# A change to a kernel

A Trainium2 kernel in raw Bass. Each change is traced through the code before it is run; then its result is given, and at the end why.

## The inputs

From the reference program:

~~~python
D_MODEL = 1024
BATCH = 1
SEQ = 512
DEPTH = 1
GRID_W = 64
CTX_LEN = 256
DA_HEADS = 4
DA_HEAD_DIM = 64
DA_V_DIM = 2 * DA_HEAD_DIM
DA_WIDTH = DA_HEADS * DA_V_DIM
HG_HEADS = 4
HG_HEAD_DIM = 128
HG_WIDTH = HG_HEADS * HG_HEAD_DIM
MIX_WIDTH = DA_WIDTH + HG_WIDTH
IN_WIDTH = 3 * DA_WIDTH + 5 * HG_WIDTH
SPLITS = (DA_WIDTH, 2 * DA_WIDTH, 3 * DA_WIDTH, 3 * DA_WIDTH + HG_WIDTH,
          3 * DA_WIDTH + 2 * HG_WIDTH, 3 * DA_WIDTH + 3 * HG_WIDTH, 3 * DA_WIDTH + 4 * HG_WIDTH)
CTX_KV_END = 3 * DA_WIDTH + 3 * HG_WIDTH
CTX_SPLITS = (DA_WIDTH, 2 * DA_WIDTH, 2 * DA_WIDTH + HG_WIDTH, 2 * DA_WIDTH + 2 * HG_WIDTH)
CHUNK = 64
Q_BLOCK = 128
N_EXPERTS = 16
CAPACITY_FACTOR = 2
EXPERT_FF = 1024
ROPE_THETA = 10000.0
NORM_EPS = 1e-6
N_MIXERS = 3
N_LAYERS_A = len(range(0, DEPTH, N_MIXERS))
N_LAYERS_B = len(range(1, DEPTH, N_MIXERS))
N_LAYERS_C = len(range(2, DEPTH, N_MIXERS))
RMS_EPS = 1e-6
D_FF = 4 * D_MODEL
CONV_W = 4
GDN_DK = 128
GDN_DV = 128
def setup_inputs(seed=0):
    out = dict(first_inputs(seed))
    for name, value in second_inputs(seed + 1).items():
        if name != "x":
            out[name + "_2"] = value
    return out
def setup_inputs(seed=0):
    import zlib
    import numpy as np
    out = dict(_drawn_inputs(seed))
    spreads = {}
    factors = {'norm_post_ffn': 3.047,
     'norm_mix_g_2': 3.326,
     'norm_mlp_g_2': 11.962,
     'gdn_o_norm_g_2': 18.12,
     'final_norm_g_2': 7.689}
    for name, (base, spread) in spreads.items():
        noise = np.random.default_rng([zlib.crc32(name.encode()), seed]).standard_normal(out[name].shape)
        drawn = base * np.exp(spread * noise) if base else spread * noise
        out[name] = jnp.asarray(drawn.astype(out[name].dtype))
    for name, factor in factors.items():
        out[name] = (out[name] * factor).astype(out[name].dtype)
    return out
~~~

## The kernel

This version passes the check below. Parts that the changes do not touch are left out, as marked.

~~~python
import math
import numpy as np
import concourse.bass as bass
import concourse.mybir as mybir
F32 = mybir.dt.float32
F32R = mybir.dt.float32r
U8 = mybir.dt.uint8
ALU = mybir.AluOpType
ACT = mybir.ActivationFunctionType
AX = mybir.AxisListType
P = 128
D = 1024
KD = D // P
T = 512
TC = 256
TT = T // P
CT = TC // P
TA = T + TC
AT = TA // P
COLS = 512
GRID_W = 64
HEADS = 4
# ... lines 23 to 29 left out
GH = 8
# ... lines 31 to 49 left out
    after = (i[:, None] > i[None, :]).astype(np.float32)
# ... lines 51 to 86 left out
    m.after = m.table[:, 3 * P:4 * P]
# ... lines 88 to 107 left out
    m.eps = place("eps", [P, 1], at)
# ... lines 109 to 112 left out
    def arena(name, shape, kb, dtype=F32):
        size = int(np.prod(shape[1:])) * (1 if dtype == U8 else 4)
        assert kb * KB + size <= 122 * KB + 0, name
        return place(name, shape, work + int(kb * KB), dtype)
# ... lines 117 to 120 left out
    m.arena, m.scratch, m.small = arena, scratch, small
    m.bank = nc.alloc_psum_tensor("bank", [P, 8, COLS], F32)
# ... lines 123 to 153 left out
def stream(eng, m, I, first, last, freed=None):
# ... lines 155 to 170 left out
        mm = pe.matmul(out, x, y, start=(start and i == 0), stop=(stop and i == 2))
    return mm
def chain(eng, sem):
    count = [0]
    def link(ins):
        count[0] += 1
        ins.then_inc(sem, 1)
        eng.wait_ge(sem, count[0])
# ... lines 179 to 189 left out
def modulation(nc, m, I):
# ... lines 191 to 198 left out
    ss = m.arena("ss1", [P, AT], 86)
    sd = m.arena("sd1", [P, AT], 86.125)
    rstd = m.arena("rstd1", [P, AT], 86.25)
    bank = m.bank
# ... lines 203 to 211 left out
    silu_ready = m.sem("silu_ready")
# ... lines 213 to 215 left out
    with nc.Block() as block:
        @block.sync
        def _(sp):
            spans = [("c", V_C), ("norm_pre_mix", V_PREMIX), ("norm_pre_ffn", V_PREFFN),
                     ("norm_mix_g_2", V_MIX2), ("norm_mlp_g_2", V_MLP2), ("b_ada", V_BADA)]
            for name, at in spans:
                src = I[name].rearrange("o (k p) -> (o k) p", p=P)
                sp.dma_start(rows[at:at + src.shape[0], :], src).then_inc(rows_in, 16)
# ... lines 224 to 234 left out
        def _(pool):
            pool.memset(m.eps[:, :], EPS).then_inc(consts_set, 1)
# ... lines 237 to 240 left out
        def _(pe):
# ... lines 242 to 245 left out
            pe.wait_ge(silu_ready, 1)
# ... lines 247 to 250 left out
        def _(act):
            act.wait_ge(vecs_ready, 1)
            act.activation(sig[:, :], m.vecs[:, V_C:V_C + 16], ACT.Sigmoid).then_inc(sig_ready, 1)
            for t in range(AT):
                act.wait_ge(x_in[0 if t < CT else 1], 16)
                act.activation(junk[:, t % 2, :], x[:, t, :], ACT.Square, accum_out=ss[:, t:t + 1]).then_inc(squares, 1)
# ... lines 257 to 260 left out
            act.activation(sd[:, :], ss[:, :], ACT.Sqrt, bias=m.eps[:, :], scale=1.0 / D).then_inc(roots, 1)
        @block.vector
        def _(dve):
            link = chain(dve, dve_step)
# ... lines 265 to 268 left out
            dve.tensor_tensor(sc[:, :, :].rearrange("p k s -> p s k"),
                              m.vecs[:, V_C:V_C + 16].rearrange("p (s k) -> p s k", s=2),
                              sig[:, :].rearrange("p (s k) -> p s k", s=2), ALU.mult).then_inc(silu_ready, 1)
# ... lines 272 to 280 left out
def hidden_transposed(nc, m, I):
    bank, hT, xn = m.bank, m.hT, m.xn1
# ... lines 283 to 285 left out
    with nc.Block() as block:
# ... lines 287 to 298 left out
        def _(dve):
            for k in range(KD):
                dve.wait_ge(turned, k + 1)
                dve.tensor_scalar(hT[:, k, TC:TA], bank[:, 2 * (k % 4), :], m.a1[:, k, 0:1], m.mod[:, k, 0:1],
                                  ALU.mult, ALU.add).then_inc(lat_out, 1)
        @block.scalar
        def _(act):
            for k in range(KD):
                act.wait_ge(turned, k + 1)
                act.activation(hT[:, k, 0:TC], bank[:, 2 * (k % 4) + 1, 0:TC], ACT.Identity,
                               scale=m.a1[:, k, 1:2], bias=m.mod[:, k, 1:2]).then_inc(ctx_out, 1)
def project_in(nc, m, I):
    bank = m.bank
# ... lines 312 to 317 left out
    for s, (name, major, ctx) in enumerate((("qT", 1, 0), ("kT", 1, 1), ("v", 0, 1), ("zf", 1, 1), ("zb", 1, 1),
                                            ("hv", 0, 1), ("hqT", 1, 0), ("hg", 0, 0))):
        dst = m.proj[name]
# ... lines 321 to 411 left out
def rotary(nc, m, I):
    bank, q, k = m.bank, m.proj["qT"], m.proj["kT"]
# ... lines 414 to 424 left out
    with nc.Block() as block:
# ... lines 426 to 440 left out
        def _(dve):
# ... lines 442 to 445 left out
            dve.tensor_reduce(le[:, 0:2], lp[:, :, :], AX.X, ALU.add).then_inc(lam_step, 1)
            for u, x in enumerate(units):
# ... lines 448 to 451 left out
                dve.tensor_tensor(x, x, tmp[:, u % 2, :], ALU.add)
# ... lines 453 to 455 left out
            dve.tensor_scalar(m.neg_lam[:, :], m.neg_lam[:, :], -LAMBDA_INIT, None, ALU.add)
# ... lines 457 to 460 left out
def attention(nc, m, I):
    bank, q, k, v, out = m.bank, m.proj["qT"], m.proj["kT"], m.proj["v"], m.mix_da
    HALF = TA // 2
    SCALE = HD ** -0.5
    units = [(h, t) for h in range(HEADS) for t in range(TT)]
# ... lines 466 to 483 left out
    with nc.Block() as block:
        @block.tensor
        def _(pe):
            for n in range(-1, N + 2):
                if n + 1 < N:
                    h, t = units[n + 1]
                    for i in range(2):
                        r = slice(HD * i, HD * (i + 1))
# ... lines 492 to 514 left out
        def _(act):
            def exp_of(n, i):
# ... lines 517 to 519 left out
                act.activation(e[:, n % 2, i, :].rearrange("p (a n) -> p a n", a=2), bank[:, 2 * i:2 * i + 2, 0:HALF],
                               ACT.Exp, bias=nb[:, n, i:i + 1], scale=SCALE,
                               accum_out=rs[:, n, i:i + 1]).then_inc(exp_ready, 1)
            for n in range(-1, N + 2):
                if n + 1 < N:
                    exp_of(n + 1, 0)
                if 0 <= n < N:
# ... lines 527 to 529 left out
                    act.activation(a2[:, :], e[:, n % 2, 1, :], ACT.Copy, scale=rl[:, n, 1:2]).then_inc(second_ready, 1)
# ... lines 531 to 543 left out
        def _(dve):
            def bias_of(n, i):
                dve.wait_ge(scores_ready, 2 * n + i + 1)
                dve.tensor_reduce(mx[:, n, i:i + 1], bank[:, 2 * i:2 * i + 2, 0:HALF], AX.XY, ALU.max).then_inc(max_ready, 1)
                dve.wait_ge(max_ready, 2 * n + i + 1)
                dve.tensor_scalar(nb[:, n, i:i + 1], mx[:, n, i:i + 1], -SCALE, None, ALU.mult).then_inc(bias_ready, 1)
            for n in range(-1, N):
                if n + 1 < N:
                    bias_of(n + 1, 0)
                if n >= 0:
                    dve.wait_ge(exp_ready, 2 * n + 2)
                    dve.reciprocal(ri[:, n, :], rs[:, n, :]).then_inc(inv_ready, 1)
# ... lines 556 to 559 left out
                if n >= 0:
# ... lines 561 to 563 left out
                    dve.scalar_tensor_tensor(out=a[:, n % 2, :], in0=e[:, n % 2, 0, :], scalar=ri[:, n, 0:1], in1=a2[:, :],
                                             op0=ALU.mult, op1=ALU.add).then_inc(diff_ready, 1)
def forget_gates(nc, m, I):
# ... lines 567 to 580 left out
    bank = m.bank
    with nc.Block() as block:
# ... lines 583 to 609 left out
        def _(dve):
            dve.tensor_copy(scb[:, :, :], m.silu_c[:, :, 0:1].to_broadcast([P, KD, P])).then_inc(wide_ready, 1)
            dve.tensor_tensor(diff[:, :], m.vecs[:, V_LB:V_LB + 8], m.vecs[:, V_LB + 8:V_LB + 16], ALU.subtract).then_inc(diff_ready, 1)
            dve.wait_ge(sig_ready, 1)
            dve.tensor_scalar(rest[:, :], lb[:, :], -1.0, 1.0, ALU.mult, ALU.add).then_inc(lb_step, 1)
            dve.wait_ge(lb_step, 1)
            for d in range(2):
                dve.wait_ge(sig_ready, 2 + d)
                for h in range(HEADS):
                    n = HEADS * d + h
                    dve.tensor_scalar(z[d][:, h, :], z[d][:, h, :], rest[:, n:n + 1], lb[:, n:n + 1], ALU.mult, ALU.add)
            link = chain(dve, rest_step)
            dve.wait_ge(gates_in, 4 * 16)
            for half, (gate, b, slabs) in enumerate(((m.gate1, 0, 2), (m.gate2, 2, 8))):
                dve.wait_ge(rest_done, slabs)
                link(dve.tensor_tensor(gate[:, :], bank[:, b:b + 2, :].rearrange("p a n -> p (a n)"), gb[:, half, :], ALU.add))
                dve.tensor_tensor(gate[:, :], gate[:, :], gp[:, half, :], ALU.mult)
            link(add_bias(dve, m, bank[:, 4, 0:32], 1))
            dve.scalar_tensor_tensor(out=m.a2[:, :], in0=m.mod[:, 24:32, 0], scalar=1.0,
                                     in1=m.vecs[:, V_PREFFN:V_PREFFN + KD], op0=ALU.add, op1=ALU.mult)
def recurrence(nc, m, I, d):
    bank, q, hv = m.bank, m.proj["hqT"], m.proj["hv"]
    reach, other = (m.proj["zf"], m.proj["zb"]) if d == 0 else (m.proj["zb"], m.proj["zf"])
    k = m.arena(f"hk{d}", [P, HEADS, TA], 0)
    left = m.arena(f"left{d}", [P, HEADS, TA], 12)
    scores = m.scores
    X = m.arena(f"hX{d}", [P, 2, HEADS, T], 92)
    ends = m.arena(f"ends{d}", [P, HEADS, AT], 118.5 + d * 0.25)
    kT = m.arena(f"hkT{d}", [P, AT, COLS], 12)
    S = m.states[d]
# ... lines 640 to 648 left out
    def total(t, L, half):
        at = L - 1 if d == 0 else 0
        v = halves(t, L)[:, :, half, at:at + 1]
        return v.to_broadcast([P, v.shape[1], L])
# ... lines 653 to 659 left out
    with nc.Block() as block:
        @block.gpsimd
        def _(pool):
# ... lines 663 to 665 left out
            for l, L in enumerate(LEVELS):
# ... lines 667 to 671 left out
                x = X[:, r % 2].rearrange("p h (n two l) -> p h n two l", two=2, l=L)
                for h in range(HEADS):
                    ins = pool.tensor_tensor(x[:, h, :, kh, :], lat_halves(k, L, TC)[:, h, :, kh, :],
# ... lines 675 to 684 left out
        def _(dve):
            dve.tensor_scalar(k[:, :, :], reach[:, :, :], -1.0, 1.0, ALU.mult, ALU.add).then_inc(k_ready, 1)
            if diag:
                dve.wait_ge(k_ready, 1)
                dve.tensor_tensor(X[:, 0], k[:, :, TC:TA], other[:, :, TC:TA], ALU.subtract).then_inc(diag_ready, 1)
                dve.wait_ge(diag_ready, 1)
                dve.tensor_scalar(X[:, 0], X[:, 0], 1.0, None, ALU.add).then_inc(diag_ready, 1)
            def read(r):
# ... lines 693 to 695 left out
                for h in range(HEADS):
                    src = bank[:, 4 * (r % 2) + h, :].rearrange("p (c t) -> p c t", c=TT)
                    dst = scores[:, h, :].rearrange("p (c t) -> p c t", c=TT)
                    if r < diag:
                        ins = dve.tensor_tensor(dst, src, m.ident.unsqueeze(1).to_broadcast([P, TT, P]), ALU.mult)
                    else:
                        mask = m.masks[:, nL * d + r - diag, :].unsqueeze(1).to_broadcast([P, TT, P])
                        ins = dve.copy_predicated(dst, mask, src)
                ins.then_inc(read_out, 1)
            for l, L in enumerate(LEVELS):
# ... lines 706 to 710 left out
                x = X[:, r % 2].rearrange("p h (n two l) -> p h n two l", two=2, l=L)
# ... lines 712 to 715 left out
                dve.wait_ge(left_grown, l + 1)
                dve.wait_ge(q_side, l + 1)
                dve.tensor_tensor(halves(reach, L)[:, :, qh, :], halves(reach, L)[:, :, qh, :],
                                  total(reach, L, kh), ALU.mult).then_inc(reach_grown, 1)
            read(rounds - 1)
            dve.wait_ge(reach_grown, nL)
            at = P - 1 if d == 0 else 0
            dve.tensor_copy(ends[:, :, :], reach[:, :, :].rearrange("p h (c t) -> p h c t", t=P)[:, :, :, at]).then_inc(ends_kept, 1)
            dve.wait_ge(ends_kept, 1)
            dve.tensor_tensor(reach[:, :, TC:TA], reach[:, :, TC:TA], q[:, :, :], ALU.mult).then_inc(q_last, 1)
            for j, c in enumerate(order):
                dve.wait_ge(gain, j + 1)
                if j == 0:
                    dve.tensor_copy(S[:, 0], bank[:, j, :]).then_inc(state, 1)
                    continue
                dve.wait_ge(state, j)
                for h in range(HEADS):
                    cut = slice(h * P, (h + 1) * P)
                    ins = dve.scalar_tensor_tensor(out=S[:, j, cut], in0=S[:, j - 1, cut], scalar=ends[:, h, c:c + 1],
                                                   in1=bank[:, j, cut], op0=ALU.mult, op1=ALU.add)
                ins.then_inc(state, 1)
        @block.tensor
        def _(pe):
            for r in range(rounds):
                if r < diag:
                    pe.wait_ge(diag_ready, 2)
                else:
                    pe.wait_ge(q_side, r - diag + 1)
                    pe.wait_ge(k_side, r - diag + 1)
                if r >= 2:
                    pe.wait_ge(read_out, r - 1)
                for h in range(HEADS):
                    for c in range(TT):
                        cut = slice(c * P, (c + 1) * P)
                        x = X[:, r % 2, h, cut]
                        mm = pe.matmul(bank[:, 4 * (r % 2) + h, cut], x, q[:, h, cut] if r < diag else x,
                                       start=True, stop=True)
                mm.then_inc(product, 1)
            pe.wait_ge(k_last, 1)
            pe.wait_ge(read_out, rounds)
            for c in range(AT):
                for h in range(HEADS):
                    mm = pe.transpose(bank[:, c, h * P:(h + 1) * P], k[:, h, c * P:(c + 1) * P], m.ident)
                mm.then_inc(k_turned, 1)
            for j, c in enumerate(order):
                pe.wait_ge(kT_ready, AT)
                for h in range(HEADS):
                    cut = slice(h * P, (h + 1) * P)
                    mm = pe.matmul(bank[:, j, cut], kT[:, c, cut], hv[:, c, cut], start=True, stop=True)
                mm.then_inc(gain, 1)
        @block.scalar
        def _(act):
            for c in range(AT):
                act.wait_ge(k_turned, c + 1)
                act.activation(kT[:, c, :], bank[:, c, :], ACT.Copy).then_inc(kT_ready, 1)
def recurrence_forward(nc, m, I):
    recurrence(nc, m, I, 0)
def recurrence_backward(nc, m, I):
    recurrence(nc, m, I, 1)
def mix_outputs(nc, m, I):
    bank, hv, hg, da = m.bank, m.proj["hv"], m.proj["hg"], m.mix_da
# ... lines 777 to 783 stand in the diff
    rstd = m.arena("mix_rstd", [P, 2, nu], 121)
    w_in = m.sem("mix_w_in")
    w_ready = m.sem("mix_w_ready")
    o_ready = m.sem("mix_o_ready")
    squared = m.sem("mix_squared")
    summed = m.sem("mix_summed")
    rooted = m.sem("mix_rooted")
    rstd_ready = m.sem("mix_rstd_ready")
    silu_ready = m.sem("mix_silu_ready")
# ... lines 793 to 800 stand in the diff
            sp.dma_start(w[:, 0, :], I["da_subln"].partition_broadcast(P)).then_inc(w_in, 16)
            sp.dma_start(w[:, 1, :], I["hg_norm"].partition_broadcast(P)).then_inc(w_in, 16)
            sp.wait_ge(w_in, 32)
        @block.tensor
        def _(pe):
            for c in range(TT):
                lat = slice(TC + c * P, TC + (c + 1) * P)
                for h in range(HEADS):
                    cut = slice(h * P, (h + 1) * P)
# ... lines 810 to 844 stand in the diff
    out = [m.sem(f"{tag}_out{i}") for i in range(2)]
    with nc.Block() as block:
        if loads is not None:
            @block.sync
            def _(sp):
                loads(sp)
        @block.tensor
        def _(pe):
            for k, tiles in enumerate(sources):
                for t, src in enumerate(tiles):
                    mm = pe.transpose(bank[:, k, t * P:(t + 1) * P], src, m.ident)
                mm.then_inc(turned, 1)
        @block.scalar
        def _(act):
            for k in range(0, KD, 2):
                act.wait_ge(turned, k + 1)
                if scale is None:
                    act.activation(dst[:, k, :], bank[:, k, :], ACT.Copy).then_inc(out[0], 1)
                elif shift is None:
                    act.activation(dst[:, k, :], bank[:, k, :], ACT.Copy, scale=scale[:, k:k + 1]).then_inc(out[0], 1)
                else:
                    act.activation(dst[:, k, :], bank[:, k, :], ACT.Identity, scale=scale[:, k:k + 1],
                                   bias=shift[:, k:k + 1]).then_inc(out[0], 1)
        @block.vector
        def _(dve):
            for k in range(1, KD, 2):
                dve.wait_ge(turned, k + 1)
                if scale is None:
                    dve.tensor_copy(dst[:, k, :], bank[:, k, :]).then_inc(out[1], 1)
                elif shift is None:
                    dve.tensor_scalar(dst[:, k, :], bank[:, k, :], scale[:, k:k + 1], None, ALU.mult).then_inc(out[1], 1)
                else:
                    dve.tensor_scalar(dst[:, k, :], bank[:, k, :], scale[:, k:k + 1], shift[:, k:k + 1],
                                      ALU.mult, ALU.add).then_inc(out[1], 1)
def rows_of(t, k):
    return [t[:, i, k * P:(k + 1) * P] for i in range(TT)]
def turn_mix(nc, m, I):
    turn_features(nc, m, "mixT", [rows_of(m.mix_da, k) for k in range(4)] + [rows_of(m.proj["hg"], k) for k in range(4)], m.mixT)
def residual(nc, m, I, tag, x, xn, products, loads, x_in=None, gate=None):
    bank = m.bank
    junk = m.arena(f"{tag}_square", [P, 2, D], 16)
    st = m.arena(f"{tag}_stats", [P, 6, TT], 121.5)
    add = m.arena(f"{tag}_add", [P, 2, D], 24)
    def name(n):
        return m.sem(f"{tag}_{n}")
    ready, squared, rooted, inverse, scaled, added = map(name, ("ready", "squared", "rooted", "inverse", "scaled", "added"))
    squared2, rooted2, inverse2 = map(name, ("squared2", "rooted2", "inverse2"))
    with nc.Block() as block:
        @block.sync
        def _(sp):
            loads(sp, ready)
        @block.tensor
        def _(pe):
            products(pe, ready)
        @block.scalar
        def _(act):
            def norm(t, src, row, squares, roots):
                act.activation(junk[:, t % 2, :], src, ACT.Square, accum_out=st[:, row, t:t + 1]).then_inc(squares, 1)
                act.wait_ge(squares, t + 1)
                act.activation(st[:, row + 1, t:t + 1], st[:, row, t:t + 1], ACT.Sqrt, bias=m.eps[:, :],
                               scale=1.0 / D).then_inc(roots, 1)
            for t in range(TT):
                if gate is not None:
                    act.wait_ge(ready, t + 1)
                    norm(t, bank[:, 2 * t:2 * t + 2, :].rearrange("p a n -> p (a n)"), 0, squared, rooted)
# ... lines 910 to 915 left out
        def _(dve):
            def normal(t):
                dve.wait_ge(rooted2, t + 1)
                dve.reciprocal(st[:, 5, t:t + 1], st[:, 4, t:t + 1]).then_inc(inverse2, 1)
                dve.wait_ge(inverse2, t + 1)
                dve.tensor_scalar(xn[:, t, :], x[:, t, :], st[:, 5, t:t + 1], None, ALU.mult)
            if x_in is not None:
                dve.wait_ge(*x_in)
            for t in range(TT):
                src = bank[:, 2 * t:2 * t + 2, :].rearrange("p a n -> p (a n)")
                dve.wait_ge(ready, t + 1)
                if gate is not None:
                    dve.wait_ge(rooted, t + 1)
                    dve.reciprocal(st[:, 2, t:t + 1], st[:, 1, t:t + 1]).then_inc(inverse, 1)
                    dve.wait_ge(inverse, t + 1)
                    dve.scalar_tensor_tensor(out=add[:, t % 2, :], in0=src, scalar=st[:, 2, t:t + 1], in1=gate[:, :],
                                             op0=ALU.mult, op1=ALU.mult).then_inc(scaled, 1)
                    dve.wait_ge(scaled, t + 1)
                    src = add[:, t % 2, :]
                dve.tensor_tensor(x[:, t, :], x[:, t, :], src, ALU.add).then_inc(added, 1)
                if t >= 1:
                    normal(t - 1)
            normal(TT - 1)
# ... lines 939 to 954 left out
def route(nc, m, I):
    bank = m.bank
# ... lines 957 to 970 left out
    wide = m.arena("aff_wide", [P, 2, T], 88)
    w_in = m.sem("router_in")
# ... lines 973 to 984 left out
    with nc.Block() as block:
        @block.sync
        def _(sp):
            sp.dma_start(wr[:, :, :], I["w_router"][0].rearrange("(k p) e -> p k e", p=P)).then_inc(w_in, 16)
            sp.dma_start(pairs[:, :, :], I["k_pairs"].rearrange("e (n p) -> e n p", p=P)).then_inc(w_in, 16)
            sp.wait_ge(w_in, 32)
        @block.tensor
        def _(pe):
            pe.wait_ge(w_in, 32)
# ... lines 994 to 1013 left out
        def _(act):
            act.wait_ge(logit_less, 1)
            act.activation(ex[:, :, :], lg[:, :, :], ACT.Exp).then_inc(expd, 1)
            for n in range(EXPERTS // 2):
# ... lines 1018 to 1020 left out
                act.activation(wide[:, n % 2, :], bank[:, 5 + 2 * (n % 2), :], ACT.Copy).then_inc(wide_ready, 1)
        @block.vector
        def _(dve):
            link = chain(dve, step)
# ... lines 1025 to 1027 left out
            link(dve.tensor_reduce(st[:, 0, :], raw, AX.X, ALU.max))
            dve.tensor_tensor(lg[:, :, :], raw, st[:, 0, :].unsqueeze(2).to_broadcast([P, TT, E]), ALU.subtract).then_inc(logit_less, 1)
            dve.wait_ge(expd, 1)
            link(dve.tensor_reduce(st[:, 1, :], ex[:, :, :], AX.X, ALU.add))
            link(dve.reciprocal(st[:, 2, :], st[:, 1, :]))
            dve.tensor_tensor(aff[:, :, :], ex[:, :, :], st[:, 2, :].unsqueeze(2).to_broadcast([P, TT, E]), ALU.mult).then_inc(aff_ready, 1)
            dve.wait_ge(aff_turned, 1)
            dve.tensor_copy(affT[:, :], bank[0:E, 1, :]).then_inc(affT_ready, 1)
            link(dve.tensor_copy(left[:, :], bank[0:E, 1, :]))
            for _ in range(CAP // 8):
                link(dve.max(top[:, :], left[:, :]))
                link(dve.match_replace(left[:, :], top[:, :], left[:, :], -1.0))
            link(dve.tensor_scalar(chosen[:, :], left[:, :], 0.0, None, ALU.is_lt))
            link(dve.tensor_tensor_scan(place[:, :], ones[:, :], chosen[:, :], 0.0, ALU.mult, ALU.add))
            dve.tensor_tensor(place[:, :], place[:, :], chosen[:, :], ALU.mult).then_inc(place_ready, 1)
            dve.wait_ge(place_turned, 1)
            link(dve.tensor_copy(posT[:, :, :], bank[:, 2, 0:TT * E].rearrange("p (t e) -> p t e", e=E)))
            for t in range(TT):
                dve.tensor_tensor(m.onehot[:, t, :].rearrange("p (e c) -> p e c", c=CAP),
                                  m.slot.unsqueeze(1).to_broadcast([P, E, CAP]),
                                  posT[:, t, :].unsqueeze(2).to_broadcast([P, E, CAP]), ALU.is_equal)
            for n in range(EXPERTS // 2):
                dve.wait_ge(wide_ready, n + 1)
                dve.scalar_tensor_tensor(out=m.spread[:, n, :], in0=bank[:, 4 + 2 * (n % 2), :], scalar=m.slot_col,
                                         in1=wide[:, n % 2, :], op0=ALU.is_equal, op1=ALU.mult).then_inc(spread_ready, 1)
def experts(nc, m, I):
    bank = m.bank
# ... lines 1055 to 1057 left out
    sig = m.arena("gate_sig", [P, COLS], 20)
    hid = m.arena("expert_hidden", [P, COLS], 22)
# ... lines 1060 to 1067 left out
    silu_ready = m.sem("expert_silu")
# ... lines 1069 to 1076 left out
    with nc.Block() as block:
        @block.sync
        def _(sp):
            done = (g_ready, u_ready, y_ready)
            with sp.Fori(0, PAIRS - 1) as i:
                for j in range(12):
# ... lines 1083 to 1085 left out
                    w = I[("w_gate", "w_up", "w_down")[q // 2]][0, bass.ds(i * 2 + e, 1), :, (q % 2) * COLS:(q % 2 + 1) * COLS]
# ... lines 1087 to 1132 left out
        def _(act):
            def take_in(i):
                act.wait_ge(gathered, i + 1)
                for k in range(4):
                    ins = act.activation(xin[:, k, :], bank[:, 0, k * P:(k + 1) * P], ACT.Identity,
                                         scale=m.a2[:, k:k + 1], bias=m.mod[:, 16 + k, 0:1])
                ins.then_inc(xin_a, 1)
            def pair(i, last):
                for r in range(2):
# ... lines 1142 to 1148 left out
                    act.activation(m.y[r * H:(r + 1) * H, bass.ds(i, 1), 0:COLS], bank[0:H, 7:8, :], ACT.Copy).then_inc(y_free_a, 1)
# ... lines 1150 to 1155 left out
        def _(dve):
            def take_in(i):
                dve.wait_ge(gathered, i + 1)
                for k in range(4, KD):
                    ins = dve.tensor_scalar(xin[:, k, :], bank[:, 1, (k - 4) * P:(k - 3) * P], m.a2[:, k:k + 1],
                                            m.mod[:, 16 + k, 0:1], ALU.mult, ALU.add)
                ins.then_inc(xin_v, 1)
            def pair(i, last):
                for r in range(2):
                    dve.wait_ge(sig_ready, i * 2 + (r + 1))
                    dve.tensor_tensor(sig[:, :], sig[:, :], bank[:, 2, :], ALU.mult).then_inc(silu_ready, 1)
                    dve.wait_ge(silu_ready, i * 2 + (r + 1))
# ... lines 1168 to 1172 left out
                    dve.tensor_copy(m.y[r * H:(r + 1) * H, bass.ds(i, 1), COLS:D], bank[H:P, 7:8, :]).then_inc(y_free_v, 1)
# ... lines 1174 to 1178 left out
def scatter(nc, m, I):
    def products(pe, ready):
        for t in range(TT):
            for n in range(2):
                for i in range(EXPERTS // 2):
                    mm = pe.matmul(m.bank[:, 2 * t + n, :], m.spread[:, i, t * P:(t + 1) * P], m.y[:, i, n * COLS:(n + 1) * COLS],
# ... lines 1185 to 1191 left out
def gdn_project(nc, m, I):
    bank = m.bank
# ... lines 1194 to 1202 left out
    w_in = m.sem("w_rates_in")
# ... lines 1204 to 1212 left out
    with nc.Block() as block:
        @block.sync
        def _(sp):
            sp.dma_start(wab[:, :, :], I["gdn_w_in_2"][0, :, 8 * COLS:8 * COLS + 2 * GH].rearrange("(k p) n -> p k n", p=P)).then_inc(w_in, 16)
# ... lines 1217 to 1254 left out
        def _(dve):
# ... lines 1256 to 1266 left out
            for u in range(QKV):
# ... lines 1268 to 1274 left out
                for d in range(1, CONV_W):
                    dve.wait_ge(conv, 4 * u + d)
                    dve.scalar_tensor_tensor(out=a[:, d:], in0=x[:, :T - d], scalar=tap(CONV_W - 1 - d), in1=a[:, d:],
                                             op0=ALU.mult, op1=ALU.add).then_inc(conv, 1)
# ... lines 1279 to 1285 left out
        def _(act):
# ... lines 1287 to 1306 left out
            act.wait_ge(w_in, 16)
            act.activation(wab_parts[0][:, :, :], wab[:, :, :], ACT.Copy).then_inc(rates_split, 1)
            for n in range(2):
                for t in range(TT):
# ... lines 1311 to 1314 left out
                    act.activation(m.gate[:, t, n * COLS:(n + 1) * COLS], bank[:, 4 * n + t, :], ACT.Copy).then_inc(gate_out, 1)
# ... lines 1316 to 1322 left out
def gdn_norms(nc, m, I):
    bank = m.bank
    NQ = 2 * GH
    order = list(range(GH, 2 * GH)) + list(range(GH))
    sq = m.arena("gdn_square", [P, 4, T], 112)
# ... lines 1328 to 1335 left out
    squared = m.sem("gdn_squared")
    sums = m.sem("gdn_sums")
    rooted = m.sem("gdn_rooted")
# ... lines 1339 to 1350 left out
    with nc.Block() as block:
# ... lines 1352 to 1357 left out
        def _(pool):
# ... lines 1359 to 1361 left out
            pool.tensor_copy(pick[:, :, :], m.ident[0:NQ, 0:NQ].unsqueeze(2).to_broadcast([NQ, NQ, P])).then_inc(pick_set, 1)
        @block.scalar
        def _(act):
            a, b = m.rates[:, :, 0:GH], m.rates[:, :, GH:2 * GH]
            for u in range(NQ):
                if u >= 4:
                    act.wait_ge(sums, u - 3)
                act.activation(sq[:, u % 4, :], m.qkvT[:, order[u], :], ACT.Square).then_inc(squared, 1)
# ... lines 1370 to 1374 left out
                if u == 3:
# ... lines 1376 to 1379 left out
                    act.activation(tm[:, 2], tm[:, 1], ACT.Exp, scale=-1.0).then_inc(act_step, 1)
                    act.wait_ge(act_step, 3)
                    act.activation(tm[:, 3], tm[:, 2], ACT.Ln, bias=m.ones[:, 0:1]).then_inc(act_step, 1)
            act.wait_ge(sums, NQ)
            act.activation(length[:, :], bank[0:NQ, 0, :], ACT.Sqrt, bias=m.eps[0:NQ, :]).then_inc(rooted, 1)
# ... lines 1385 to 1392 left out
        def _(pe):
            pe.wait_ge(column_set, 2)
            for u in range(NQ):
                pe.wait_ge(squared, u + 1)
# ... lines 1397 to 1429 left out
        def _(dve):
            link = chain(dve, step)
# ... lines 1432 to 1440 left out
            dve.tensor_tensor(m.g[:, :, :], tm[:, 0], rb[:, 0, :].unsqueeze(1).to_broadcast([P, TT, GH]), ALU.mult).then_inc(g_ready, 1)
            link(dve.tensor_scalar(m.neg_beta[:, :, :], m.beta[:, :, :], -1.0, None, ALU.mult))
            dve.wait_ge(rooted, 1)
            dve.reciprocal(inv_length[:, :], length[:, :]).then_inc(inverse, 1)
# ... lines 1445 to 1451 left out
def gdn_pairs(nc, m, I):
    bank = m.bank
# ... lines 1454 to 1464 left out
    def heads(v):
        return v.rearrange("p (h n) -> p h n", h=4)
    with nc.Block() as block:
        @block.gpsimd
        def _(pool):
            for n in range(-1, NB):
                b = n + 1
                if b < NB:
# ... lines 1473 to 1476 left out
                    pool.tensor_tensor(heads(gm[:, b % 2, :]), m.after.unsqueeze(1).to_broadcast([P, 4, P]),
                                       m.g[:, c, hs].unsqueeze(2).to_broadcast([P, 4, P]), ALU.mult).then_inc(gm_ready, 1)
                    pool.tensor_tensor(m.negA[:, b], m.after.unsqueeze(1).to_broadcast([P, 4, P]),
                                       m.neg_beta[:, c, hs].unsqueeze(2).to_broadcast([P, 4, P]), ALU.mult).then_inc(nb_ready, 1)
# ... lines 1481 to 1486 left out
                pool.tensor_tensor(m.qkT[:, b], m.qkT[:, b], m.upto.unsqueeze(1).to_broadcast([P, 4, P]), ALU.mult).then_inc(masked, 1)
# ... lines 1488 to 1517 left out
        def _(dve):
            link = chain(dve, step)
# ... lines 1520 to 1529 left out
def gdn_inverse(nc, m, I):
    bank = m.bank
    sg = m.arena("gdn_gate_sig", [P, D], 116)
    w = m.arena("gdn_norm_w", [P, P], 120)
    w_in, sig, gated = m.sem("gdn_norm_w_in"), m.sem("gdn_gate_sig_ready"), m.sem("gdn_gated")
    NB = TT * 2
    X = m.arena("inv_X", [P, 2, COLS], 112)
# ... lines 1537 to 1546 left out
    with nc.Block() as block:
        @block.sync
        def _(sp):
            sp.dma_start(w[:, :], I["gdn_o_norm_g_2"].partition_broadcast(P)).then_inc(w_in, 16)
        @block.gpsimd
        def _(pool):
            pool.wait_ge(w_in, 16)
            for t in range(TT):
# ... lines 1555 to 1557 left out
                heads = m.gate[:, t, :].rearrange("p (h n) -> p h n", n=P)
# ... lines 1559 to 1591 left out
        def _(act):
            for b in range(2):
                act.activation(m.invT[:, b], identities, ACT.Copy).then_inc(invT_set, 1)
            for r in range(len(rounds)):
# ... lines 1596 to 1600 left out
                act.activation(X[:, r % 2, :], bank[:, r % 2, :], ACT.Copy).then_inc(x_out, 1)
# ... lines 1602 to 1621 left out
def gdn_scan(nc, m, I):
    bank = m.bank
    NB = TT * 2
    S = m.arena("gdn_state", [P, 2, COLS], 112)
# ... lines 1626 to 1628 left out
    ks_ready, r_ready, new_ready, new_out, late_ready, qs_ready, o_ready, ds_ready, oi_ready, o_out, s_ready = [
# ... lines 1630 to 1632 left out
    with nc.Block() as block:
        @block.tensor
        def _(pe):
            for c in range(TT):
# ... lines 1637 to 1661 left out
                for g in range(2):
# ... lines 1663 to 1668 left out
                    mm.then_inc(o_ready, 1)
        @block.scalar
        def _(act):
            for c in range(TT):
                for g in range(2):
                    n = 2 * c + g
                    act.wait_ge(late_ready, n + 1)
                    if c:
                        act.wait_ge(o_ready, n - 1)
                    act.activation(new[:, g, :], bank[:, 4 + g, :], ACT.Copy).then_inc(new_out, 1)
                for g in range(2 if c else 0):
# ... lines 1680 to 1682 left out
                    for h in range(4):
                        ins = act.activation(oi[:, g, cut(h)], bank[:, 2 + g, cut(h)], ACT.Copy,
                                             scale=m.decays[:, 0, c, 4 * g + h:4 * g + h + 1])
                    ins.then_inc(oi_ready, 1)
        @block.vector
        def _(dve):
            for c in range(TT):
                for g in range(2 if c else 0):
                    dve.wait_ge(ks_ready, 2 * (c - 1) + g + 1)
                    for h in range(4):
                        v = m.vtok[:, c, cut(4 * g + h)]
                        ins = dve.scalar_tensor_tensor(out=v, in0=bank[:, g, cut(h)],
# ... lines 1695 to 1704 left out
                for g in range(2):
# ... lines 1706 to 1709 left out
                    elif c < TT - 1:
                        dve.wait_ge(qs_ready, n - 1)
                        dve.wait_ge(s_ready, n - 1)
                        for h in range(4):
                            ins = dve.scalar_tensor_tensor(out=S[:, g, cut(h)], in0=S[:, g, cut(h)],
# ... lines 1715 to 1717 left out
                for g in range(2):
                    n = 2 * c + g
                    dve.wait_ge(o_ready, n + 1)
                    o = m.vtok[:, c, 4 * g * P:4 * (g + 1) * P]
                    if c:
                        dve.wait_ge(oi_ready, n - 1)
                        dve.tensor_tensor(o, bank[:, 6 + g, :], oi[:, g, :], ALU.add).then_inc(o_out, 1)
                    else:
                        dve.tensor_copy(o, bank[:, 6 + g, :]).then_inc(o_out, 1)
def gdn_gate(nc, m, I):
    o, gate = m.vtok, m.gate
    sq = m.arena("gdn_o_square", [P, TT, D], 16)
    ss = m.arena("gdn_o_ss", [P, TT, GH], 113)
    sd = m.arena("gdn_o_sd", [P, TT, GH], 114)
    rstd = m.arena("gdn_o_rstd", [P, TT, GH], 115)
    squared, summed, rooted, inverse, scaled = [
        m.sem(f"gdn_gate_{n}") for n in ("squared", "summed", "rooted", "inverse", "scaled")]
    def heads(v):
        return v.rearrange("p (h n) -> p h n", n=P)
    with nc.Block() as block:
        @block.scalar
        def _(act):
            for t in range(TT + 1):
                if t < TT:
                    act.activation(sq[:, t, :], o[:, t, :], ACT.Square).then_inc(squared, 1)
                if t >= 1:
                    act.wait_ge(summed, t)
                    act.activation(sd[:, t - 1, :], ss[:, t - 1, :], ACT.Sqrt, bias=m.eps[:, :], scale=1.0 / P).then_inc(rooted, 1)
        @block.vector
        def _(dve):
            for t in range(TT + 1):
                if t < TT:
                    dve.wait_ge(squared, t + 1)
                    dve.tensor_reduce(ss[:, t, :], heads(sq[:, t, :]), AX.X, ALU.add).then_inc(summed, 1)
                if t >= 1:
                    n = t - 1
                    dve.wait_ge(rooted, n + 1)
                    dve.reciprocal(rstd[:, n, :], sd[:, n, :]).then_inc(inverse, 1)
# ... lines 1756 to 1784 left out
def mlp(nc, m, I, out):
    bank, x = m.bank, m.x
# ... lines 1787 to 1792 left out
    sq = m.arena("mlp_relu2", [P, 2, T], 116)
# ... lines 1794 to 1801 left out
    relu, squared = m.sem("mlp_relu_ready"), m.sem("mlp_squared")
    up_hi, up_lo = m.sem("up_hi_ready"), m.sem("up_lo_ready")
    added = m.sem("mlp_added")
    w_in, sums, roots, inverse = m.sem("final_w_in"), m.sem("final_sums"), m.sem("final_roots"), m.sem("final_inverse")
# ... lines 1806 to 1808 left out
        return sum(n is None for _, _, _, n in quarters[:q])
    with nc.Block() as block:
        @block.sync
        def _(sp):
            sp.dma_start(w[:, :], I["final_norm_g_2"].rearrange("(o d) -> o d", o=1).partition_broadcast(P)).then_inc(w_in, 16)
# ... lines 1814 to 1843 left out
        def _(act):
# ... lines 1845 to 1855 left out
            for q, (s, i, g, n) in enumerate(quarters):
                if n is None:
                    u = ups(q)
                    act.wait_ge(used, q + 1)
                    if u >= 2:
                        act.wait_ge(squared, u - 1)
# ... lines 1862 to 1864 left out
                if n is None:
                    act.wait_ge(squared, u + 1)
                    act.activation(up[0][:, u % KD, :], sq[:, u % 2, :], ACT.Copy).then_inc(up_hi, 1)
            for t in range(TT):
# ... lines 1869 to 1873 left out
                act.activation(junk[:, t % 2, :], x[:, t, :], ACT.Square, accum_out=st[:, 0, t:t + 1]).then_inc(sums, 1)
                act.wait_ge(sums, t + 1)
                act.activation(st[:, 1, t:t + 1], st[:, 0, t:t + 1], ACT.Sqrt, bias=m.eps[:, :], scale=1.0 / D).then_inc(roots, 1)
        @block.gpsimd
        def _(pool):
            for u in range(GROUPS * KD):
# ... lines 1880 to 1882 left out
                pool.tensor_tensor(sq[:, u % 2, :], r[:, u % 2, :], r[:, u % 2, :], ALU.mult).then_inc(squared, 1)
        @block.vector
        def _(dve):
# ... lines 1886 to 1896 left out
            for q, (s, i, g, n) in enumerate(quarters):
                if n is None:
                    u = ups(q)
                    dve.wait_ge(up_hi, u + 1)
                    dve.tensor_tensor(up[1][:, u % KD, :], sq[:, u % 2, :], up[0][:, u % KD, :], ALU.subtract).then_inc(up_lo, 1)
                elif i == 3:
                    dve.wait_ge(used, q + 1)
                    for t in range(TT):
                        o = x[:, t, n * COLS:(n + 1) * COLS]
                        dve.tensor_tensor(o, o, bank[:, 4 + t, :], ALU.add).then_inc(added, 1)
                if q + NB < NQ:
                    rest(q + NB)
            dve.wait_ge(w_in, 16)
            for t in range(TT):
                dve.wait_ge(roots, t + 1)
                dve.reciprocal(st[:, 2, t:t + 1], st[:, 1, t:t + 1]).then_inc(inverse, 1)
# ... lines 1913 to 1915 left out
def build(nc, I, out, stop=None, dump=None):
# ... lines 1917 to 1988 left out
    I = {name: nc.dram_tensor(name, a.shape, mybir.dt.from_np(a.dtype), kind="ExternalInput").ap()
         for name, a in arrays.items()}
# ... lines 1991 to 1994 left out
~~~

## The check

Each version is built for the chip and then run in the instruction-level simulator with its race detector on. The run must end, and the outputs must be finite and agree with the reference within bounds. A version can fail by a data race, a semaphore race, a deadlock, NaN or inf, wrong values, a read of memory that it has not written, or a refusal by the build. The simulator fills memory that was never written with NaN and refuses most reads of bytes that still belong to an earlier tile. The race detector takes semaphore waits and drains, with what follows from them, as order. Queue order serves between TensorE's matmuls and transposes, except in the row-tile case below; on another engine it does not order a compute instruction's write after an earlier compute instruction's read, whatever the distance. It also counts as data races, when nothing orders them, two engines on one PSUM bank and 32-partition quadrant, reads included; two matmuls from different row tiles of one tiling mode into one bank and quadrant; and two Pool instructions in which different Q7 cores both read or both write the same 16 partitions, the cores being counted from each operand's start partition. A wait on an engine's compute instruction covers its earlier compute instructions. Most reads of SBUF or PSUM bytes last written under another tensor's name are refused, padding included.

## Change 1, to the kernel above

~~~diff
--- before.py
+++ after.py
@@ -777,7 +777,7 @@
     nu = TT * HEADS
     sq = m.arena("mix_square", [P, 2, TT, COLS], 0)
     sg = m.arena("mix_sig", [P, TT, COLS], 16)
-    o = m.arena("mix_o", [P, TT, COLS], 24)
+    o = m.arena("mix_o", [P, 2, COLS], 102)
     w = m.arena("mix_norm_w", [P, 2, P], 119.5)
     ss = m.arena("mix_ss", [P, 2, nu], 120.5)
     sd = m.arena("mix_sd", [P, 2, nu], 120.75)
@@ -793,8 +793,8 @@
     step = m.sem("mix_step")
     def heads(t):
         return t.rearrange("p t (h v) -> p (t h) v", v=P)
-    def wide(v):
-        return v.unsqueeze(2).to_broadcast([P, nu, P])
+    def tile(c):
+        return slice(c * HEADS, (c + 1) * HEADS)
     with nc.Block() as block:
         @block.sync
         def _(sp):
@@ -810,35 +810,53 @@
                     pe.matmul(bank[:, c, cut], m.scores[:, h, c * P:(c + 1) * P], hv[:, CT + c, cut], start=True, stop=False)
                     pe.matmul(bank[:, c, cut], m.proj["zf"][:, h, lat], m.states[0][:, 1 + c, cut], start=False, stop=False)
                     mm = pe.matmul(bank[:, c, cut], m.proj["zb"][:, h, lat], m.states[1][:, 1 + TT - 1 - c, cut], start=False, stop=True)
-            mm.then_inc(o_ready, 1)
+                mm.then_inc(o_ready, 1)
         @block.scalar
         def _(act):
             act.activation(sq[:, 0], da[:, :, :], ACT.Square).then_inc(squared, 1)
             act.activation(sg[:, :, :], hg[:, :, :], ACT.Sigmoid).then_inc(silu_ready, 1)
-            act.wait_ge(o_ready, 1)
-            act.activation(sq[:, 1], bank[:, 0:TT, :], ACT.Square).then_inc(squared, 1)
-            act.wait_ge(summed, 2)
-            act.activation(sd[:, :, :], ss[:, :, :], ACT.Sqrt, bias=m.eps[:, :], scale=1.0 / P).then_inc(rooted, 1)
+            act.wait_ge(summed, 1)
+            act.activation(sd[:, 0, :], ss[:, 0, :], ACT.Sqrt, bias=m.eps[:, :], scale=1.0 / P).then_inc(rooted, 1)
+            for c in range(TT + 1):
+                if c < TT:
+                    act.wait_ge(o_ready, c + 1)
+                    act.activation(sq[:, 1, c], bank[:, c, :], ACT.Square).then_inc(squared, 1)
+                if c >= 1:
+                    act.wait_ge(summed, c + 1)
+                    act.activation(sd[:, 1, tile(c - 1)], ss[:, 1, tile(c - 1)], ACT.Sqrt, bias=m.eps[:, :], scale=1.0 / P).then_inc(rooted, 1)
         @block.gpsimd
         def _(pool):
             pool.wait_ge(silu_ready, 1)
             pool.tensor_tensor(hg[:, :, :], hg[:, :, :], sg[:, :, :], ALU.mult).then_inc(silu_ready, 1)
+            pool.wait_ge(silu_ready, 2)
+            pool.wait_ge(w_in, 32)
+            pool.tensor_tensor(heads(hg[:, :, :]), heads(hg[:, :, :]), w[:, 1, :].unsqueeze(1).to_broadcast([P, nu, P]),
+                               ALU.mult).then_inc(silu_ready, 1)
         @block.vector
         def _(dve):
             link = chain(dve, step)
+            dve.wait_ge(squared, 1)
+            dve.tensor_reduce(ss[:, 0, :], heads(sq[:, 0]), AX.X, ALU.add).then_inc(summed, 1)
             dve.wait_ge(w_in, 32)
             dve.tensor_scalar(w[:, 0, :], w[:, 0, :], 1.0 - LAMBDA_INIT, None, ALU.mult).then_inc(w_ready, 1)
-            for i in range(2):
-                dve.wait_ge(squared, i + 1)
-                dve.tensor_reduce(ss[:, i, :], heads(sq[:, i]), AX.X, ALU.add).then_inc(summed, 1)
             dve.wait_ge(rooted, 1)
-            link(dve.reciprocal(rstd[:, :, :], sd[:, :, :]))
+            link(dve.reciprocal(rstd[:, 0, :], sd[:, 0, :]))
+            link(dve.tensor_tensor(heads(da[:, :, :]), heads(da[:, :, :]), rstd[:, 0, :].unsqueeze(2).to_broadcast([P, nu, P]), ALU.mult))
             dve.wait_ge(w_ready, 1)
-            for src, dst, i in ((bank[:, 0:TT, :], o[:, :, :], 1), (da[:, :, :], da[:, :, :], 0)):
-                link(dve.tensor_tensor(heads(dst), heads(src), wide(rstd[:, i, :]), ALU.mult))
-                link(dve.tensor_tensor(heads(dst), heads(dst), w[:, i, :].unsqueeze(1).to_broadcast([P, nu, P]), ALU.mult))
-            dve.wait_ge(silu_ready, 2)
-            dve.tensor_tensor(hg[:, :, :], hg[:, :, :], o[:, :, :], ALU.mult)
+            dve.tensor_tensor(heads(da[:, :, :]), heads(da[:, :, :]), w[:, 0, :].unsqueeze(1).to_broadcast([P, nu, P]), ALU.mult)
+            def normal(c):
+                dve.wait_ge(rooted, c + 2)
+                link(dve.reciprocal(rstd[:, 1, tile(c)], sd[:, 1, tile(c)]))
+                link(dve.tensor_tensor(o[:, c % 2, :].rearrange("p (h v) -> p h v", v=P), bank[:, c, :].rearrange("p (h v) -> p h v", v=P),
+                                       rstd[:, 1, tile(c)].unsqueeze(2).to_broadcast([P, HEADS, P]), ALU.mult))
+                dve.wait_ge(silu_ready, 3)
+                dve.tensor_tensor(hg[:, c, :], hg[:, c, :], o[:, c % 2, :], ALU.mult)
+            for c in range(TT):
+                dve.wait_ge(squared, c + 2)
+                dve.tensor_reduce(ss[:, 1, tile(c)], sq[:, 1, c].rearrange("p (h v) -> p h v", v=P), AX.X, ALU.add).then_inc(summed, 1)
+                if c >= 1:
+                    normal(c - 1)
+            normal(TT - 1)
 def turn_features(nc, m, tag, sources, dst, scale=None, shift=None, loads=None):
     bank = m.bank
     turned = m.sem(f"{tag}_turned")
~~~

### Trace

1. The diff, hunk by hunk.
 - `o` becomes `[P, 2, COLS]` at 102 KB instead of `[P, TT, COLS]` at 24 KB.
 - `wide` goes; `tile(c)` arrives, a 4-wide slice of the 16 (t, h) statistics.
 - Tensor: `o_ready` is incremented once per chunk c instead of once in all.
 - Scalar: the root is split into one for `da` and one per chunk; Square runs per bank c.
 - Pool: a second multiply of `hg` by `w[:, 1, :]`, with `silu_ready` going to 3.
 - Vector: the `da` half comes first, then a per-chunk reduce and `normal(c)` on bank c, `o[:, c % 2, :]` and `hg[:, c, :]`.

2. Placement of `o`. Size is 2 * 512 * 4 = 4096 bytes, so it covers 102 to 106 KB, below the 122 KB bound. In this function `sq` covers 0 to 16, `sg` 16 to 24, and the small ones lie at 119.5 and above, so nothing here overlaps. Could 102 to 106 hold something live, such as `m.scores`, `m.states`, `hv`, `zf`, `zb`, or `mix_da`? `recurrence` places `hX{d}` at 92 with 2 * 4 * 512 * 4 = 16 KB, covering 92 to 108, and writes it while `scores`, `states`, `hv`, `zf` and `zb` are in use. Those cannot share it. `mix_da` and `hg` come from stages defined earlier. The address lines and the order of the build are left out, but in the definition order both must survive `hX`. `hX` is dead once the last recurrence block ends. Each half of `o` is written by the Vector product before the `hg` multiply reads it, so no byte is read under an old name.

3. Tensor increments. The last matmul for each c is h = 3, so `o_ready` goes 1, 2, 3, 4. Scalar waits `o_ready, c + 1`: 1 for c=0, 4 for c=3. A wait on an engine's compute instruction covers its earlier compute instructions, so all twelve matmuls of bank c are complete. Does PE still touch bank c afterwards? Its next output is `bank[:, c + 1, cut]`, another bank. The Trainium skill's PSUM page says that `first_mm` clears bits over the 2 KiB bank on the written quadrants; the heads of one bank still run one after another, each group closing before the next starts, and data stay put.

4. Scalar against Vector on one PSUM bank, reads included. Scalar reads bank c in Square(c). Vector reads bank c only in `normal(c)`, after `dve.wait_ge(rooted, c + 2)`. `rooted` counts 1 for `da`, then 2, 3, 4, 5 for chunks 0 to 3. The root of chunk c is issued after Square(c) and waits on `summed`, which needs the Vector reduce that waited on Square(c)'s `squared`. Hence Square(c) has finished. While Vector reads bank 0, Scalar may read bank 2 and PE write bank 3; these are different banks. No collision.

5. Counts and possible deadlock. `squared`: `da` gives 1, Square(c) gives c+2; Vector waits 1, then c+2. `summed`: the first reduce gives 1, chunk c gives c+2; Scalar at loop index c waits c+1 for chunk c-1, which matches.
 Run: Scalar waits `summed` 1, which Vector supplies after `squared` 1 alone. Root gives `rooted` 1. Vector finishes `da` meanwhile. Scalar c=0: Square(0), `squared` 2. c=1: Square(1), `squared` 3, then waits `summed` 2. Vector c=0 reduces chunk 0, `summed` 2; c=1 waits `squared` 3, reduces, then `normal(0)` waits `rooted` 2. Middle, c=2: Square(2) precedes the wait on `summed` 3, already supplied by Vector's c=1 reduce. Last: Scalar index 4 waits `summed` 5, supplied by the c=3 reduce ahead of `normal(2)`, which needs `rooted` 4 from Scalar index 3. `normal(3)` then meets `rooted` 5. No cycle. Each of these semaphores has one incrementing engine.

6. `silu_ready` has two incrementing engines: could the increments be confused? Scalar gives 1; Pool waits 1, gives 2, waits 2, gives 3. The chain is strictly ordered, and only Vector waits 3. The Pool wait on 2 orders the read of `hg` after its first write. `w[:, 1, :]` is covered by `pool.wait_ge(w_in, 32)`, the full total of two DMAs. Vector writes only `w[:, 0, :]`, disjoint bytes. Operands are all SBUF, start at partition 0 and cover 128 partitions, so each Q7 core stays on its own rows.

7. The `da` half. Scalar's Square read is ordered before Vector's in-place write by `rooted` 1. The reciprocal and first multiply are linked; `w_ready` 1 orders the scaled weight, since Vector waits on its own write. The final `da` multiply carries no increment, but nothing later in the block touches `da`, and later linked waits cover it.

8. Two-slot reuse of `o`. `normal(0)` ends with the un-incremented read of `o[:, 0, :]`; `normal(2)` overwrites that slot. Queue order alone would not order this write after that read. Is there a wait? `normal(1)` begins with `link(dve.reciprocal(...))`, whose wait on `step` follows that multiply on the same engine and covers it. The same holds for slot 1 between `normal(1)` and `normal(3)`. In each trip the linked product is also waited on before `hg` uses it.

9. Shapes and engine rules. `sq[:, 1, c]` is [P, 512], seen as [P, 4, 128], reducing to the 4-wide `ss[:, 1, tile(c)]`. The product has one PSUM input and a broadcast [P, 4, 128] SBUF operand. `sq[:, 0]` through `heads` gives [P, 16, 128] against 16 statistics. Chunk c's tile, 4c to 4c+4, agrees with the (t h) order. `hg` gets silu, weight and normalised output, the same product as before in another order. No use of `wide` remains.

10. Weighing. The riskiest accesses are the new place of `o`, closed by the coexistence with `hX`, and the slot reuse of `o`, closed by the link in the next `normal`. No fault was found; a pass is forecast, with the unseen address map as the remaining doubt.

Verdict before the run: it passes the check (chance of passing: 92 in 100).

### Result

The version passed the check.

## Why change 1 passed

A near version failed with a data race:

~~~text
RaceCondition: Single-core race (core 0)
WRITE(mix_o_3996) without proper synchronization with prior op READ(scores_73) which is PE instruction #2107, but this WRITE is only synchronized with PE instructions through #2106.
Prior Instruction I-4033 :  PE Matmult out=[dt.float32@bank_set+1024:[[4096, 128], [1, 128]]] in=[dt.float32@hv_69_set+2048:[[3072, 128], [1, 128]], dt.float32@scores_73_set+256:[[2048, 128], [1, 128]]] start_tensor_calc=True stop_tensor_calc=False tile_size=(128, 128) tile_position=(0, 0) 
[cut]
~~~

From that version to this one:

~~~diff
--- before.py
+++ after.py
@@ -778,5 +778,5 @@
     sq = m.arena("mix_square", [P, 2, TT, COLS], 0)
     sg = m.arena("mix_sig", [P, TT, COLS], 16)
-    o = m.arena("mix_o", [P, TT, COLS], 24)
+    o = m.arena("mix_o", [P, 2, COLS], 102)
     w = m.arena("mix_norm_w", [P, 2, P], 119.5)
     ss = m.arena("mix_ss", [P, 2, nu], 120.5)
@@ -848,8 +848,8 @@
                 dve.wait_ge(rooted, c + 2)
                 link(dve.reciprocal(rstd[:, 1, tile(c)], sd[:, 1, tile(c)]))
-                link(dve.tensor_tensor(o[:, c, :].rearrange("p (h v) -> p h v", v=P), bank[:, c, :].rearrange("p (h v) -> p h v", v=P),
+                link(dve.tensor_tensor(o[:, c % 2, :].rearrange("p (h v) -> p h v", v=P), bank[:, c, :].rearrange("p (h v) -> p h v", v=P),
                                        rstd[:, 1, tile(c)].unsqueeze(2).to_broadcast([P, HEADS, P]), ALU.mult))
                 dve.wait_ge(silu_ready, 3)
-                dve.tensor_tensor(hg[:, c, :], hg[:, c, :], o[:, c, :], ALU.mult)
+                dve.tensor_tensor(hg[:, c, :], hg[:, c, :], o[:, c % 2, :], ALU.mult)
             for c in range(TT):
                 dve.wait_ge(squared, c + 2)
~~~

The place that could most easily break is where `o` sits. It is now written while PE is still reading operands for later chunks.

In the near version `o` was `[P, TT, COLS]` at 24. The message shows a write to `mix_o` meeting a PE read of `scores`, so those bytes are shared. The PE operands are `bank` offset 1024 (bank 2), `hv` 2048 (row 4, so c = 2) and `scores` 256 (h = 0, c = 2). That makes it the first matmul of chunk 2.

The write is the product in `normal(0)`: only `normal` writes `o`, and `normal(1)` already waits past chunk 2. It waits `rooted` 2, reached after Square(1), which waited `o_ready` 2. That covers PE through chunk 1 only, which fits "only synchronized with PE instructions through #2106".

In the kernel before the change the one `mm.then_inc(o_ready, 1)` came after all chunks, so every `scores` read preceded the write.

`o = m.arena("mix_o", [P, 2, COLS], 102)` covers 102 to 106 KB, inside `hX` at 92 to 108. `recurrence` writes `hX` while `scores`, `states[0]`, `hv`, `zf` and `zb` are in use, so the new place shares no bytes with them. `states[1]` is filled only after the last read of `X`, so for it the evidence is the passing run. Slot reuse through `c % 2` is ordered by the `link` on the next `normal`'s reciprocal.

The deciding rule, from the message and the stated race check, is that an engine's write needs a wait or a drain, or what follows from them, covering another engine's earlier reads of the same bytes.

The trace in hindsight. The forecast was right. Step 2 decided it: 102 to 106 KB lies inside `hX`, which cannot share bytes with `scores`, `states[0]`, `hv`, `zf` or `zb`. Step 8 closed the two-slot reuse.

Step 2 goes too far in one place: the backward recurrence writes `states[1]` only after its last read of `hX`, so the use of `hX` does not by itself bar a shared place for `states[1]`. 

The trace did not ask why 24 KB had become unsafe, namely that the per-chunk `o_ready` drops the wait on later chunks' `scores` reads; the near run supplies that. Step 2 rested on left-out address lines and the build order for `mix_da` and `hg`. The pass settles that doubt, named again in step 10, for the simulator's race detector and value check; a chip run is not run.

To carry over. When one completion signal after a whole matmul loop is split into one per chunk, check every buffer the consumer writes for bytes shared with operands that later chunks still read. The old single wait may have been what made that sharing safe.
